# A change to a kernel

A Trainium2 kernel in raw Bass. Each change is traced through the code before it is run; then its result is given, and at the end why.

## The inputs

From the reference program:

~~~python
D_MODEL = 2048
BATCH = 1
SEQ = 256
DEPTH = 1
RET_QK_DIM = 128
RET_V_DIM = 256
RET_HEADS = D_MODEL // RET_V_DIM
RET_QK_WIDTH = RET_HEADS * RET_QK_DIM
RET_WIDTH = RET_HEADS * RET_V_DIM
CHUNK = 128
DIFF_HEAD_DIM = 128
DIFF_V_DIM = 2 * DIFF_HEAD_DIM
DIFF_HEADS = D_MODEL // DIFF_V_DIM
DIFF_QK_WIDTH = DIFF_HEADS * 2 * DIFF_HEAD_DIM
DIFF_WIDTH = DIFF_HEADS * DIFF_V_DIM
Q_BLOCK = 128
ROPE_THETA = 10000.0
NORM_EPS = 1e-6
SUBLN_EPS = 1e-5
SPLIT_SIZES = (RET_QK_WIDTH, RET_QK_WIDTH, RET_WIDTH, RET_WIDTH,
               DIFF_QK_WIDTH, DIFF_QK_WIDTH, DIFF_WIDTH, DIFF_WIDTH,
               D_MODEL, D_MODEL)
SPLIT_POINTS = tuple(int(v) for v in np.cumsum(SPLIT_SIZES)[:-1])
IN_WIDTH = int(sum(SPLIT_SIZES))
kernel_name = 'hybrid_retention_diffattn_gated_block'
_drawn_inputs = setup_inputs
def setup_inputs(seed: int = 0) -> dict:
    key = jax.random.key(seed)
    ks = jax.random.split(key, 12)
    f32 = jnp.float32
    x = jax.random.normal(ks[0], (BATCH, SEQ, D_MODEL), f32)
    norm_w = 1.0 + 0.02 * jax.random.normal(ks[1], (DEPTH, D_MODEL), f32)
    w_in = jax.random.normal(ks[2], (DEPTH, D_MODEL, IN_WIDTH), f32) * D_MODEL ** -0.5
    w_ret_up = jax.random.normal(ks[3], (DEPTH, RET_WIDTH, D_MODEL), f32) * RET_WIDTH ** -0.5
    w_diff_up = jax.random.normal(ks[4], (DEPTH, DIFF_WIDTH, D_MODEL), f32) * DIFF_WIDTH ** -0.5
    w_out = jax.random.normal(ks[5], (DEPTH, D_MODEL, D_MODEL), f32) * D_MODEL ** -0.5
    lambda_q1 = 0.1 * jax.random.normal(ks[6], (DEPTH, DIFF_HEAD_DIM), f32)
    lambda_k1 = 0.1 * jax.random.normal(ks[7], (DEPTH, DIFF_HEAD_DIM), f32)
    lambda_q2 = 0.1 * jax.random.normal(ks[8], (DEPTH, DIFF_HEAD_DIM), f32)
    lambda_k2 = 0.1 * jax.random.normal(ks[9], (DEPTH, DIFF_HEAD_DIM), f32)
    subln_w = 1.0 + 0.02 * jax.random.normal(ks[10], (DEPTH, DIFF_V_DIM), f32)
    final_norm_w = 1.0 + 0.02 * jax.random.normal(ks[11], (D_MODEL,), f32)
    return {'x': x, 'norm_w': norm_w, 'w_in': w_in, 'w_ret_up': w_ret_up,
            'w_diff_up': w_diff_up, 'w_out': w_out, 'lambda_q1': lambda_q1,
            'lambda_k1': lambda_k1, 'lambda_q2': lambda_q2, 'lambda_k2': lambda_k2,
            'subln_w': subln_w, 'final_norm_w': final_norm_w}
def setup_inputs(seed=0):
    import zlib
    import numpy as np
    out = dict(_drawn_inputs(seed))
    spreads = {}
    factors = {'norm_w': 3.48,
     'lambda_q1': 30.988,
     'lambda_q2': 4.15,
     'lambda_k2': 5.648,
     'subln_w': 22.432,
     'final_norm_w': 8.457,
     'lambda_k1': 2.671}
    for name, (base, spread) in spreads.items():
        noise = np.random.default_rng([zlib.crc32(name.encode()), seed]).standard_normal(out[name].shape)
        drawn = base * np.exp(spread * noise) if base else spread * noise
        out[name] = jnp.asarray(drawn.astype(out[name].dtype))
    for name, factor in factors.items():
        out[name] = (out[name] * factor).astype(out[name].dtype)
    return out
~~~

## The kernel

This version passes the check below. Parts that the changes do not touch are left out, as marked.

~~~python
from contextlib import ExitStack
import numpy as np
import concourse.bass as bass
from concourse import mybir
P = 128
F32 = mybir.dt.float32
F32R = mybir.dt.float32r
ALU = mybir.AluOpType
ACT = mybir.ActivationFunctionType
AX_X = mybir.AxisListType.X
TOKENS, D = 256, 2048
BLOCKS = TOKENS // P
KT = D // P
COLS = 512
KU = 2
UNITS = KT // KU
RING = 4
AHEAD = 3
GROUPS_D = D // COLS
HALF = COLS // 2
QK = 128
V = 256
HEADS = D // V
# ... lines 24 to 30 left out
RET_ITS, RET_G = 2, 6
DIFF_ITS, DIFF_G = 4, 4
RET_UNITS, DIFF_UNITS = RET_G * UNITS, DIFF_G * UNITS
D_UNITS = GROUPS_D * UNITS
U_RET = 0
U_RET_GATE = U_RET + RET_ITS * RET_UNITS
U_UP = U_RET_GATE + D_UNITS
U_DIFF = U_UP + D_UNITS
U_DIFF_GATE = U_DIFF + DIFF_ITS * DIFF_UNITS
U_TAIL = U_DIFF_GATE + D_UNITS
U_OUT = U_TAIL + D_UNITS
U_END = U_OUT + D_UNITS
PAIR_COLS = 2 * COLS
PAIRED = (U_RET_GATE, U_UP, U_DIFF_GATE, U_OUT)
PAIRED_FIRST = (G_RET, 0, G_DIFF, 0)
RET_GATE, UP, DIFF_GATE, OUT = range(4)
PAIR_GROUPS = D // PAIR_COLS
SEVEN_AT = (2, 5)
N_SEVEN = len(SEVEN_AT)
SUMS = 4
# ... lines 51 to 58 left out
FIRST = UNITS - AHEAD
HALVED = 4
ROTATE_Q, ROTATE_K = 13, 17
DIFF_ROTATE_Q, DIFF_ROTATE_K = 10, 16
SQUARE = 32
STRIPS = P // SQUARE
# ... lines 65 to 70 stand in the diff
        yield g, 0
    for u in range(1, UNITS // 2):
        for g in range(2):
            yield g, u
    for g in range(2):
        for u in range(UNITS // 2, UNITS):
# ... lines 77 to 80 left out
X_PAIR_AT = {ORDER.index((0, j)): j for j in range(UNITS)}
def unit_at(n):
    return ORDER[n] if n < len(ORDER) else (n // UNITS, n % UNITS)
def paired(n):
    for phase, first in enumerate(PAIRED):
        if first <= n < first + PAIR_GROUPS * KT:
            return phase * PAIR_GROUPS + (n - first) // KT, (n - first) % KT
# ... lines 88 to 93 stand in the diff
    return (j + 1) * UNITS + (late if j == GROUPS_D - 1 else u)
def pair_banks(group):
    lower, upper = (4, 5, 0, 1), (2, 3, 6, 7)
    return (lower, upper) if group in (0, 2, 4, 7) else (upper, lower)
def phase_of(group):
    return group // PAIR_GROUPS
def first_group(phase):
    return phase * PAIR_GROUPS
LAST_GROUP = first_group(OUT) + PAIR_GROUPS - 1
# ... lines 103 to 106 left out
    for it in range(RET_ITS):
        for first, step in ((RQ, COLS), (RK, COLS), (RZ, 2 * COLS), (RZ + COLS, 2 * COLS), (RV, 2 * COLS),
                            (RV + COLS, 2 * COLS)):
            yield "in", it * step + first
    for name, first in (("in", G_RET), ("ret_up", 0)):
        for j in range(GROUPS_D):
            yield name, first + j * COLS
    for it in range(DIFF_ITS):
        for first in (DQ, DK, DZ, DV):
            yield "in", it * COLS + first
    for name, first in (("in", G_DIFF), ("diff_up", 0), ("out", 0)):
        for j in range(GROUPS_D):
            yield name, first + j * COLS
def ret_low(it, j):
    return it * 3 + (1 + j)
def ret_high(it, j):
    return it * 4 + (1 + j)
def diff_q(it):
    return 1 + it
def diff_kv(it, j):
    return ret_low(RET_ITS, 0) + it * 2 + j
def diff_z(it):
    return ret_low(RET_ITS, 0) + it
def diff_high(it, j):
    return ret_high(RET_ITS, 0) + it * 3 + j
# ... lines 132 to 137 left out
def diff_turns(it, j):
    return RET_ITS * 4 + it * 4 + j
def tail_turns(j):
    return RET_ITS * 4 + DIFF_ITS * 4 + j
def build(nc, x, x_t, norm_w, w_in, w_ret_up, w_diff_up, w_out, lambda_q1, lambda_k1, lambda_q2,
# ... lines 143 to 146 left out
    with ExitStack() as ctx:
# ... lines 148 to 170 left out
        rot = sb("rot", [P, 2, COLS])
# ... lines 172 to 176 left out
        lam_dot = sb("lam_dot", [P, 2])
        lam_exp = sb("lam_exp", [P, 2])
# ... lines 179 to 216 left out
        drained = [sem(f"drained{b}") for b in range(8)]
# ... lines 218 to 224 left out
        lam_step = sem("lam_step")
        sub_ready = sem("sub_ready")
        neg_lam_ready = sem("neg_lam_ready")
# ... lines 228 to 252 left out
        mt_lo_ready = sem("mt_lo_ready")
# ... lines 254 to 262 left out
        sevens_done = sem("sevens_done")
        own_filled = sem("own_filled")
        own_drained = sem("own_drained")
        first_copied = sem("first_copied")
# ... lines 267 to 270 left out
        mt_hi_ready = sem("mt_hi_ready")
# ... lines 272 to 324 left out
        def weight_sums(group):
            first = (group % PAIR_GROUPS) * PAIR_COLS
# ... lines 327 to 344 left out
        def own_full(eng, group, i):
            if i < SUMS - 1:
                eng.wait_ge(own_filled, (SUMS - 1) * group + i + 1)
            else:
                eng.wait_ge(units_done, PAIRED[phase_of(group)] + (group % PAIR_GROUPS + 1) * KT + RING)
# ... lines 350 to 358 left out
        def _(sp):
            def load_unit(w, n, u, col):
# ... lines 361 to 371 left out
                elif paired(n)[0] is not None:
                    group, k = paired(n)
                    first = PAIRED_FIRST[phase_of(group)] + (group % PAIR_GROUPS) * PAIR_COLS
# ... lines 375 to 389 left out
            def turn_head(m, event, head):
                if head >= 2:
                    sp.wait_ge(ot_lo_ready, head - 1)
                turn(m % 2, event, rot[:, m % 2, :].rearrange("p (i e) -> p i e", i=STRIPS), P)
# ... lines 394 to 396 left out
            for turn_of in range(len(groups)):
                for n in range(turn_of * UNITS, (turn_of + 1) * UNITS):
                    g, u = unit_at(n)
                    name, col = groups[g]
                    for it in range(RET_ITS):
                        s = n - TURN_LAG - U_RET - it * RET_UNITS
                        if s in (ROTATE_Q, ROTATE_Q + 1):
# ... lines 404 to 411 stand in the diff
                        if s in (DIFF_ROTATE_Q, DIFF_ROTATE_Q + 1):
                            turn_left(s - DIFF_ROTATE_Q, diff_turns(it, 0))
                        if s in (DIFF_ROTATE_K, DIFF_ROTATE_K + 1):
# ... lines 415 to 422 stand in the diff
                        load_x_t(sp, n - 4, 2)
                    load_unit(weight[name], n, u, col)
                    if n == U_TAIL + 9:
                        sp.wait_ge(gates_ready, 2 * SUMS * PAIR_GROUPS)
# ... lines 427 to 443 left out
                    if n == 34:
                        sp.dma_start(sub08[:, :], subln_w.broadcast_to([P, V])).then_inc(tables_landed, 16)
# ... lines 446 to 517 left out
        def _(act):
# ... lines 519 to 528 left out
            def round_sums(group, u):
                count = sevens_before(group, u)
                act.wait_ge(weight_sums_ready, count + 1)
                if count:
                    act.wait_ge(sevens_done, count)
                if group in (first_group(RET_GATE), first_group(DIFF_GATE)) and u == SEVEN_AT[0]:
                    for b in range(BLOCKS):
                        act.wait_ge(filled[6 + b], (ret_high(RET_ITS, 0) if group == 0 else diff_high(DIFF_ITS, 0)))
                act.activation(v_hi[:, :, :], weight_sums(group)[:, :, :], ACT.Copy).then_inc(sum_hi_ready, 1)
            def round_token_sums(phase, a):
                act.wait_ge(sums_ready, N_SEVEN * phase + a + 1)
                if phase == RET_GATE:
                    act.wait_ge(filled[7], ret_high(RET_ITS - 1, 1) + 1)
                elif phase == DIFF_GATE:
                    act.wait_ge(filled[7], diff_high(DIFF_ITS - 1, 1) + 1)
                else:
                    act.wait_ge(sevens_done, first_group(phase) * N_SEVEN - N_SEVEN + a + 1)
                act.activation(xsum_hi[:, a, :, :], xsum(phase, a), ACT.Copy).then_inc(sums_hi_ready, 1)
            def gates(group):
                dst = mixed if phase_of(group) == RET_GATE else gate
                for i in range(SUMS):
                    b, j = pair_blocks(group)[i]
                    act.wait_ge(own_drained, SUMS * group + i + 1)
                    act.activation(dst[:, b, j * COLS:(j + 1) * COLS], shared_part(group, i), ACT.Sigmoid,
                                   scale=x_rstd[:, b:b + 1]).then_inc(gates_ready, 1)
            def copy_first(group):
                act.wait_ge(sevens_done, N_SEVEN * (group + 1))
                act.activation(shared_part(group, 0), bank[pair_banks(group)[1][0]][:, :], ACT.Copy).then_inc(first_copied, 1)
            def split_hi(n, u):
                s = u % RING
                group, k = paired(n)
                if group is not None and k // KU in SEVEN_AT:
# ... lines 561 to 574 stand in the diff
                group_done(n_last)
                for b in range(BLOCKS):
                    act.activation(zs[:, b, half * COLS:(half + 1) * COLS], bank[banks + b][:, :], ACT.Sigmoid,
                                   scale=x_rstd[:, b:b + 1]) \
                       .then_inc(z_sigmoid, 1)
            def read_v(n_last, banks, half):
# ... lines 581 to 593 left out
            def round_strips(dst, strips, b, event, ready):
                act.wait_ge(turned[b], TURN * (event + 1))
                act.activation(rows_of(dst, b), by_heads(strips), ACT.Copy).then_inc(ready, 1)
# ... lines 597 to 642 left out
            def ret_step(it, s):
                n0 = U_RET + it * RET_UNITS
# ... lines 645 to 659 left out
                if s in (36, 37):
                    for m in range(2):
                        act.wait_ge(drained[6 + m], ret_high(it, 1) + 1)
                    read_keys_hi(s - 36, scores_t(s - 36), keys_hi(s - 36))
                if s in (46, 47):
                    act.wait_ge(filled[6 + s - 46], ret_high(it, 2) + 1)
# ... lines 666 to 677 left out
            def diff_step(it, s):
                n0 = U_DIFF + it * DIFF_UNITS
# ... lines 680 to 682 left out
                if s in (DIFF_ROTATE_Q + 4, DIFF_ROTATE_Q + 5):
                    b = s - (DIFF_ROTATE_Q + 4)
                    round_strips(left_hi, left_strips(b), b, diff_turns(it, 0), left_hi_ready)
                if s == DIFF_ROTATE_Q + 6:
                    copy_left(0)
                if s in (DIFF_ROTATE_K + 4, DIFF_ROTATE_K + 5):
                    b = s - (DIFF_ROTATE_K + 4)
# ... lines 690 to 695 stand in the diff
                        last = act.activation(p, p, ACT.Exp, bias=neg_max[:, a, j:j + 1],
                                              accum_out=row_sum[:, a, j:j + 1])
                    last.then_inc(exp_done, 1)
                if s == 27:
                    sigmoid_z(n0 + 23, 0, 0)
                if s == 31:
                    for a in range(2):
                        act.wait_ge(turned[a], TURN * (diff_turns(it, 2) + 1))
# ... lines 704 to 709 left out
            def read_mt_hi(j, half):
                for b in range(BLOCKS):
                    act.wait_ge(merged_turned[b], TURN * (j + 1))
                k = 4 * j + 2 * half
                act.activation(by_strips(xt_hi[:, k:k + 2, :]), mixed_t(half), ACT.Copy) \
                   .then_inc(mt_hi_ready, 1)
            def square_h(e):
                group, i = e // SUMS, e % SUMS
                b, j = pair_blocks(group)[i]
                act.wait_ge(h_ready, e + 1)
                if e:
# ... lines 721 to 729 stand in the diff
            def square_last(i):
                e = SUMS + i
                b, j = pair_blocks(PAIR_GROUPS - 1)[i]
                own_full(act, LAST_GROUP, i)
                act.wait_ge(h_squared, e)
                act.activation(junk[:, e % 2, :], bank[pair_banks(LAST_GROUP)[0][i]][:, :], ACT.Square,
                               accum_out=h_ss[:, b, j:j + 1]).then_inc(h_squared, 1)
            def scale_h(b):
                act.wait_ge(h_weighted, SUMS)
                act.wait_ge(h_row_step[b], 3)
                for c in (0, 1):
                    y = mixed[:, b, c * COLS:(c + 1) * COLS]
                    act.activation(y, y, ACT.Copy, scale=h_rstd[:, b:b + 1]).then_inc(y_early, 1)
# ... lines 743 to 749 stand in the diff
                for it in range(DIFF_ITS):
                    diff_step(it, q - U_DIFF - it * DIFF_UNITS)
                for phase in range(len(PAIRED)):
# ... lines 753 to 780 stand in the diff
            scale_h(0)
            square_last(3)
            scale_h(1)
            act.wait_ge(y_early, (GROUPS_D // 2) * BLOCKS)
            act.dma_start(out[P:2 * P, COLS:2 * COLS], mixed[:, 1, COLS:2 * COLS]).then_inc(stored, 16)
        @block.vector
        def _(dve):
            dve.sem_inc(units_split, 2 * RING)
            for b in range(8):
                dve.sem_inc(drained[b], 1)
            def sum_weights(n, group, u):
                s, count = n % RING, sevens_before(group, u)
                for i in range(2):
                    dve.wait_ge(raw_landed[s + i], (n - s) * 4 + 16)
                b12, b22, b21 = KU * s, KU * s + 2, KU * s + 3
                if count:
                    dve.wait_ge(sum_lo_ready, count)
                dve.tensor_tensor(weight_sums(group)[:, 0, :].rearrange("p (a n) -> p a n", a=2), raw_blocks[:, b12 + 1:b12 + 3, :],
                                  raw_blocks[:, b12:b12 + 1, :].broadcast_to([P, 2, COLS]), ALU.subtract) \
                   .then_inc(weight_sums_step, 1)
                dve.wait_ge(weight_sums_step, 2 * count + 1)
                dve.tensor_tensor(weight_sum(group, 2), raw_blocks[:, b22, :], weight_sum(group, 0), ALU.add).then_inc(weight_sums_step, 1)
                dve.wait_ge(weight_sums_step, 2 * count + 2)
                dve.tensor_tensor(weight_sum(group, 3), raw_blocks[:, b21, :], weight_sum(group, 2), ALU.subtract) \
                   .then_inc(weight_sums_ready, 1)
# ... lines 806 to 811 left out
            def rest_of_sums(group, u):
                dve.wait_ge(sum_hi_ready, sevens_before(group, u) + 1)
                dve.tensor_tensor(v_lo[:, :, :], weight_sums(group)[:, :, :], v_hi[:, :, :].bitcast(F32), ALU.subtract).then_inc(sum_lo_ready, 1)
            def sum_tokens(phase, a, hi, lo):
                count, tiles = N_SEVEN * phase + a, slice(KU * SEVEN_AT[a], KU * (SEVEN_AT[a] + 1))
                both, sums = whole(phase, a), xsum(phase, a)
                if phase == UP:
                    dve.wait_ge(ot_lo_ready, SEVEN_AT[a] + 1)
                if phase == OUT:
                    dve.wait_ge(mt_lo_ready, SEVEN_AT[a] + 1)
                dve.tensor_tensor(both, hi[:, tiles, :].bitcast(F32), lo[:, tiles, :].bitcast(F32), ALU.add) \
                   .then_inc(reads_joined, 1)
                dve.wait_ge(reads_joined, count + 1)
# ... lines 825 to 829 left out
                dve.wait_ge(sums_step, 2 * count + 1)
                dve.scalar_tensor_tensor(out=sums[:, 1, :], in0=sums[:, 0, :], scalar=-1.0, in1=a11,
                                         op0=ALU.mult, op1=ALU.subtract).then_inc(sums_step, 1)
                dve.wait_ge(sums_step, 2 * count + 2)
                dve.tensor_tensor(sums[:, 3, :], a12, sums[:, 1, :], ALU.subtract).then_inc(sums_ready, 1)
            def rest_of_token_sums(phase, a):
                dve.wait_ge(sums_hi_ready, N_SEVEN * phase + a + 1)
# ... lines 837 to 847 left out
                dve.tensor_tensor(parts[3], parts[2], bank[b5][:, :], ALU.add)
                dve.tensor_tensor(parts[1], parts[1], bank[b5][:, :], ALU.add).then_inc(shared_drained, 1)
# ... lines 850 to 870 stand in the diff
                if event:
                    dve.wait_ge(turned[slot], TURN * min(event, tail_turns(0)))
# ... lines 873 to 878 left out
            def rotate(kind, r, banks, uses, b, event):
# ... lines 880 to 890 left out
                dve.tensor_tensor(rot[:, 1, :].rearrange("p (m s d) -> p m s d", s=2, d=64),
                                  src[:, :].rearrange("p (m s d) -> p m s d", s=2, d=64)[:, :, ::-1, :],
                                  sin, ALU.mult).then_inc(drained[banks + b], 1)
                dve.wait_ge(rot_parts, r + 1)
                dve.wait_ge(drained[banks + b], uses + 1)
# ... lines 896 to 898 left out
            def read_v_lo(count, banks, half):
                for b in range(BLOCKS):
                    cols = slice(half * COLS, (half + 1) * COLS)
                    dve.wait_ge(v_hi_ready, count + (b + 1))
                    dve.scalar_tensor_tensor(out=v_lo[:, b, cols], in0=bank[banks + b][:, :], scalar=x_rstd[:, b:b + 1],
                                             in1=v_hi[:, b, cols].bitcast(F32), op0=ALU.mult, op1=ALU.subtract) \
                       .then_inc(drained[banks + b], 1)
            def read_keys_lo(count, src, hi, dst):
                dve.wait_ge(keys_hi_ready, count + 1)
                dve.tensor_tensor(dst, src, hi.bitcast(F32), ALU.subtract).then_inc(keys_lo_ready, 1)
            def strips_rest(dst, hi, strips, b, hi_ready, count, ready):
                dve.wait_ge(hi_ready, count + 1)
                dve.tensor_tensor(rows_of(dst, b), by_heads(strips), rows_of(hi, b).bitcast(F32), ALU.subtract) \
                   .then_inc(ready, 1)
# ... lines 913 to 918 left out
            def norm_head(m, head, zcol, uses, event):
                src = bank[6 + m % 2]
                dve.wait_ge(rstd_ready, head + 1)
                for b in range(BLOCKS):
                    last = dve.scalar_tensor_tensor(
                        out=normed[:, m % 2, :, b, :], in0=src[:, b * V:(b + 1) * V].rearrange("p (e t) -> p e t", t=P),
                        scalar=rstd[:, m % 2, b:b + 1], in1=zs[:, b, zcol:zcol + V].rearrange("p (e t) -> p e t", t=P),
                        op0=ALU.mult, op1=ALU.mult)
                last.then_inc(drained[6 + m % 2], 1)
                dve.wait_ge(drained[6 + m % 2], uses + 1)
                turn_squares(m % 2, event, normed[:, m % 2, :, :, :].rearrange("p e b t -> p (e b t)"), P, True, False)
            def read_ot_lo(m, head, count):
                dve.wait_ge(ot_hi_ready, count + 1)
                lo = ot_lo[:, head * 2:head * 2 + 2, :].rearrange("p k (b i r) -> p (k b) i r", b=BLOCKS, i=STRIPS)
                hi = ot_hi[:, head * 2:head * 2 + 2, :].rearrange("p k (b i r) -> p (k b) i r", b=BLOCKS, i=STRIPS)
                dve.tensor_tensor(lo, head_t(m), hi.bitcast(F32), ALU.subtract) \
                   .then_inc(ot_lo_ready, 1)
# ... lines 936 to 966 left out
            def ret_step(it, s):
                n0 = U_RET + it * RET_UNITS
# ... lines 969 to 984 left out
                for m in {25: (0, 1), 28: (2, 3)}.get(s, ()):
# ... lines 986 to 988 left out
                    dve.wait_ge(filled[6 + m % 2], ret_high(it, m // 2) + 1)
                    head = decay_sb[:, it * 4 + m, :]
                    dve.tensor_tensor(scores_t(m)[:, 0:2 * P], src[:, 0:2 * P], head, ALU.mult)
                    dve.tensor_tensor(scores_t(m)[:, 2 * P:3 * P], src[:, 2 * P:3 * P], head[:, 0:P], ALU.mult) \
                       .then_inc(drained[6 + m % 2], 1)
# ... lines 994 to 1000 left out
                    read_v_lo(it * 4, 0, 0)
                if s in (47, 48):
# ... lines 1003 to 1017 stand in the diff
                    last = dve.tensor_tensor_reduce(out=lam_row(4 + i), in0=lam_row(2 * i), in1=lam_row(2 * i + 1), scale=1.0,
                                                    scalar=0.0, op0=ALU.mult, op1=ALU.add, accum_out=lam_dot[:, i:i + 1])
                last.then_inc(lam_step, 1)
                dve.wait_ge(tables_landed, 16 * 2)
                dve.tensor_scalar(sub08[:, :], sub08[:, :], 1.0 - LAM_INIT, None, ALU.mult).then_inc(sub_ready, 1)
            def lambda_whole():
                dve.wait_ge(lam_step, 2)
                dve.scalar_tensor_tensor(out=neg_lam[:, :], in0=lam_exp[:, 1:2], scalar=-LAM_INIT, in1=lam_exp[:, 0:1],
                                         op0=ALU.add, op1=ALU.subtract).then_inc(neg_lam_ready, 1)
# ... lines 1027 to 1031 left out
            def merge_ret(group, i):
# ... lines 1033 to 1036 left out
                dve.wait_ge(own_drained, SUMS * group + i + 1)
                cols = slice(j * COLS, (j + 1) * COLS)
                dve.wait_ge(gates_ready, SUMS * PAIR_GROUPS)
                dve.tensor_tensor(mixed[:, b, cols], mixed[:, b, cols], part, ALU.mult)
            def diff_step(it, s):
                n0 = U_DIFF + it * DIFF_UNITS
# ... lines 1043 to 1045 left out
                if s == DIFF_ROTATE_Q:
                    dve.wait_ge(rope_ready, 2 * BLOCKS)
                    dve.wait_ge(ot_lo_ready, HEADS + 2 * it)
# ... lines 1049 to 1062 left out
                if s in (23, 25):
                    a = (s - 23) // 2
                    for src, keys, c0, j0 in ((6, 2 * P, 0, 0), (7, P, 4 * P, 2)):
                        dve.wait_ge(filled[src], diff_high(it, a) + 1)
# ... lines 1067 to 1073 left out
                        last.then_inc(drained[src], 1)
                    dve.wait_ge(drained[6], diff_high(it, a) + 1)
                    dve.wait_ge(drained[7], diff_high(it, a) + 1)
# ... lines 1077 to 1082 stand in the diff
                    dve.wait_ge(exp_done, it * 2 + (a + 1))
                    dve.reciprocal(inv_sum[:, a, :], row_sum[:, a, :]).then_inc(comb_step, 1)
# ... lines 1085 to 1099 left out
                    turn_squares(a, diff_turns(it, 2), attn_of(a), 3 * SQUARE, False, False)
                if s == 29:
                    gate_z(it * 2 + 4 * RET_ITS, 0, 0, 0)
                if s == 32:
                    for a in range(2):
# ... lines 1105 to 1114 stand in the diff
                dve.wait_ge(gates_ready, 2 * SUMS * PAIR_GROUPS)
                banks = tail_banks(j)
                for b in range(BLOCKS):
                    dve.tensor_tensor(gate[:, b, cols], gate[:, b, cols], bank[banks + b][:, :], ALU.mult) \
                       .then_inc(drained[banks + b], 1)
            def add_diff(j):
                cols = slice(j * COLS, (j + 1) * COLS)
                banks = tail_banks(j)
                for b in range(BLOCKS):
                    dve.wait_ge(drained[banks + b], tail_low(j) + 1)
# ... lines 1125 to 1132 left out
            def read_mt_lo(j, half):
                dve.wait_ge(mt_hi_ready, 2 * j + half + 1)
                k = 4 * j + 2 * half
                dve.tensor_tensor(by_strips(xt_lo[:, k:k + 2, :]), mixed_t(half),
                                  by_strips(xt_hi[:, k:k + 2, :]).bitcast(F32),
                                  ALU.subtract).then_inc(mt_lo_ready, 1)
# ... lines 1139 to 1152 left out
                dve.wait_ge(h_ready, i + 1)
                dve.tensor_tensor(mixed[:, b, cols], gate[:, b, cols], final_w[:, cols], ALU.mult).then_inc(h_weighted, 1)
            for q in range(FIRST, U_END):
# ... lines 1156 to 1181 stand in the diff
                            sum_tokens(phase, a, *((xt_hi, xt_lo), (ot_hi, ot_lo), (xt_hi, xt_lo), (xt_hi, xt_lo))[phase])
                        if q == REST_AT[phase][a]:
                            rest_of_token_sums(phase, a)
                    for p in range(PAIR_GROUPS):
                        group, s = first_group(phase) + p, q - PAIRED[phase] - p * KT
                        if s == KT - AHEAD:
                            join_shared(group)
                        for i in range(SUMS):
                            if s == (KT - 2 if i < SUMS - 1 else KT - 1):
                                if phase in (RET_GATE, DIFF_GATE):
                                    gate_own(group, i)
                                if phase == UP:
                                    merge_ret(group, i)
                                if group == first_group(OUT):
                                    add_own(group, i)
# ... lines 1197 to 1202 stand in the diff
                dve.wait_ge(h_row_step[b], step)
            def scale_last(i):
                cols = slice(pair_blocks(group)[i][1] * COLS, (pair_blocks(group)[i][1] + 1) * COLS)
# ... lines 1206 to 1214 left out
            dve.wait_ge(h_squared, SUMS)
# ... lines 1216 to 1221 left out
            dve.wait_ge(h_squared, SUMS + 1)
            add_square(0, j + 1, h_most, h_more, 1)
            dve.wait_ge(h_squared, SUMS + 2)
            add_square(0, j, h_more, h_ms, 2)
            dve.wait_ge(h_row_step[0], 3)
            scale_h(0, j)
            scale_h(0, j + 1)
            dve.wait_ge(h_squared, SUMS + 3)
# ... lines 1230 to 1237 stand in the diff
        def _(pe):
            pe.wait_ge(ones_ready, 1)
# ... lines 1240 to 1244 left out
            def start_group(banks, uses):
                for b in range(BLOCKS):
                    pe.wait_ge(drained[banks + b], uses)
# ... lines 1248 to 1309 left out
            def seven_by_weights(n, k, own, shared, t_hi, t_lo):
                u = k // KU
                a, first, last = SEVEN_AT.index(u), u == SEVEN_AT[0], u == SEVEN_AT[-1]
# ... lines 1313 to 1318 left out
                by_weight(shared[0], tile_of(t_hi, k, 0), tile_of(t_lo, k, 0), hi_blocks[:, b11, :], lo_blocks[:, b11, :],
                          first, last).then_inc(units_done, KU)
            def seven_by_sums(group, k, own, shared, t_hi, t_lo):
                u = k // KU
                a, first, last = SEVEN_AT.index(u), u == SEVEN_AT[0], u == SEVEN_AT[-1]
                pe.wait_ge(sum_lo_ready, sevens_before(group, u) + 1)
# ... lines 1325 to 1330 stand in the diff
            def keys_by_v(dst, a, x, b, v_col, start, stop):
                hi, lo = keys_hi(a)[:, x * P:(x + 1) * P], keys_lo(a)[:, x * P:(x + 1) * P]
                cols = slice(v_col, v_col + V)
# ... lines 1334 to 1345 left out
            def ret_products(it, s):
                if s in (24, 27):
                    for m in range(2 * (s // 27), 2 * (s // 27) + 2):
                        pe.wait_ge(right_lo_ready, BLOCKS * (it + 1))
                        pe.wait_ge(left_lo_ready, BLOCKS * (it + 1))
                        pe.wait_ge(drained[6 + m % 2], ret_high(it, m // 2))
# ... lines 1352 to 1356 left out
                if s in (43, 50):
                    for m in range(2 * (s // 50), 2 * (s // 50) + 2):
                        for b in range(BLOCKS):
                            pe.wait_ge(drained[2 * (m // 2) + b], ret_low(it, 3))
                        pe.wait_ge(drained[6 + m % 2], ret_high(it, 2 + m // 2))
# ... lines 1362 to 1364 left out
            def diff_products(it, s):
                if s in (22, 24):
                    a = (s - 22) // 2
                    pe.wait_ge(left_lo_ready, BLOCKS * (RET_ITS + it + 1))
                    pe.wait_ge(left_whole_ready, RET_ITS + it + 1)
                    pe.wait_ge(right_lo_ready, BLOCKS * (RET_ITS + it + 1))
                    for b in range(BLOCKS):
                        pe.wait_ge(drained[6 + b], diff_high(it, a))
# ... lines 1373 to 1379 left out
                if s == 34:
                    for a in range(2):
                        for b in range(BLOCKS):
                            pe.wait_ge(drained[2 + b], diff_kv(it, 2))
                        pe.wait_ge(keys_lo_ready, it * 2 + (4 * RET_ITS + a + 1))
                        pe.wait_ge(drained[6 + a], diff_high(it, 2))
# ... lines 1386 to 1392 left out
            def own_free(group):
                own = pair_banks(group)[0]
                if group == first_group(RET_GATE):
                    for bk in own[2:]:
                        pe.wait_ge(drained[bk], ret_low(RET_ITS, 0))
                elif group == first_group(DIFF_GATE):
                    for bk in own[:2]:
                        pe.wait_ge(drained[bk], diff_q(DIFF_ITS))
                    for bk in own[2:]:
                        pe.wait_ge(drained[bk], diff_z(DIFF_ITS))
                elif phase_of(group) == OUT:
                    pe.wait_ge(x_in_banks, SUMS * (group - first_group(OUT) + 1))
# ... lines 1405 to 1419 stand in the diff
                elif group == LAST_GROUP:
                    pe.wait_ge(h_ready, SUMS)
                else:
                    pe.wait_ge(own_drained, SUMS * group)
            def pair_group(group, t_hi, t_lo, ready, count):
                n0 = PAIRED[phase_of(group)] + (group % PAIR_GROUPS) * KT
                own, shared = pair_banks(group)
                joined = group == LAST_GROUP
                by_bank = 2 * KU if joined else KU
                pe.wait_ge(ready, count - KU)
                own_free(group)
                for k in range(KT - by_bank):
                    if k // KU in SEVEN_AT:
                        if k % KU:
# ... lines 1434 to 1453 stand in the diff
                for group in range(first_group(phase), first_group(phase) + PAIR_GROUPS):
                    pair_group(group, t_hi, t_lo, ready, count)
            for it in range(RET_ITS):
                n0 = U_RET + it * RET_UNITS
                for s in range(RET_UNITS):
                    g, u = unit_at(s) if it == 0 else (s // UNITS, s % UNITS)
# ... lines 1460 to 1466 left out
            for it in range(DIFF_ITS):
                n0 = U_DIFF + it * DIFF_UNITS
                for s in range(DIFF_UNITS):
                    g, u = s // UNITS, s % UNITS
                    banks = (4, 2, 0, 2)[g]
                    if it == 0 and s == 0:
                        pe.wait_ge(first_copied, first_group(DIFF_GATE))
                        pe.wait_ge(shared_drained, first_group(DIFF_GATE))
                    if it == 0 and s == UNITS:
                        pe.wait_ge(own_drained, SUMS * first_group(DIFF_GATE))
# ... lines 1477 to 1481 left out
            for s in range(GROUPS_D * UNITS):
                g, u = s // UNITS, s % UNITS
                banks = tail_banks(g)
                if s == 0:
                    pe.wait_ge(first_copied, first_group(OUT))
                    pe.wait_ge(shared_drained, first_group(OUT))
                if u == 0:
                    start_group(banks, tail_low(g))
                if g == 0 and u in (0, 6):
                    pe.wait_ge(ot_lo_ready, 2 * HEADS - 2 + 2 * (u // 6))
# ... lines 1492 to 1495 left out
def shape_constants():
    f = np.float32
    pos = np.arange(TOKENS, dtype=f)
    half = QK // 2
# ... lines 1500 to 1537 left out
~~~

## The check

Each version is built for the chip and then run in the instruction-level simulator with its race detector on. The run must end, and the outputs must be finite and agree with the reference within bounds. A version can fail by a data race, a semaphore race, a deadlock, NaN or inf, wrong values, a read of memory that it has not written, or a refusal by the build. The simulator fills memory that was never written with NaN and refuses most reads of bytes that still belong to an earlier tile.

## Change 1, to the kernel above

~~~diff
--- before.py
+++ after.py
@@ -65,6 +65,7 @@
 TURN = 16 * STRIPS
 WARM_UPS = 8
 TURN_LAG = AHEAD + RING + 1
+LAMBDA_AT = U_RET + 43
 X_AGAIN_AT = (U_TAIL + 20, U_TAIL + 28, U_OUT + 17, U_OUT + 18)
 def first_order():
     for g in range(3):
@@ -88,6 +89,18 @@
     return None, None
 def sums_first(n):
     return n >= U_OUT + KT + KU * SEVEN_AT[-1]
+def starts_seven(n):
+    group, k = paired(n)
+    return group is not None and k % KU == 0 and k // KU in SEVEN_AT
+def sums_behind(n):
+    group, k = paired(n)
+    if group is None:
+        return None
+    for u in SEVEN_AT:
+        late = group in (first_group(RET_GATE), first_group(DIFF_GATE)) and u == SEVEN_AT[0]
+        if k == KU * (u + 1) + (1 if late else 0):
+            return u
+    return None
 def sevens_before(group, u):
     return group * N_SEVEN + SEVEN_AT.index(u)
 def tail_step(j, u, late):
@@ -404,8 +417,8 @@
                             turn_right(s - ROTATE_Q, ret_turns(it, 0))
                         if s in (ROTATE_K, ROTATE_K + 1):
                             turn_left(s - ROTATE_K, ret_turns(it, 1))
-                        if s in (45, 46, 52, 53):
-                            m = {45: 0, 46: 1, 52: 2, 53: 3}[s]
+                        if s in (45, 46, 51, 52):
+                            m = {45: 0, 46: 1, 51: 2, 52: 3}[s]
                             turn_head(m, ret_turns(it, 2 + m // 2), it * 4 + m)
                     for it in range(DIFF_ITS):
                         s = n - TURN_LAG - U_DIFF - it * DIFF_UNITS
@@ -415,8 +428,8 @@
                             turn_right(s - DIFF_ROTATE_K, diff_turns(it, 1))
                         if s in (26, 28):
                             turn_attn((s - 26) // 2, diff_turns(it, 2))
-                        if s in (36, 37):
-                            turn_head(s - 36, diff_turns(it, 3), it * 2 + (HEADS + s - 36))
+                        if s in (35, 36):
+                            turn_head(s - 35, diff_turns(it, 3), it * 2 + (HEADS + s - 35))
                     if n in (3, 5, 7):
                         load_x_t(sp, n // 2, 1)
                     if n in (8, 10):
@@ -561,14 +574,14 @@
                     if k % KU == 0:
                         round_seven(n, group, k // KU)
                     return
-                sums_behind = group is not None and k % KU == 0 and k // KU - 1 in SEVEN_AT
-                if sums_behind and sums_first(n):
-                    round_sums(group, k // KU - 1)
+                behind = sums_behind(n)
+                if behind is not None and sums_first(n):
+                    round_sums(group, behind)
                 act.wait_ge(units_done, n + 1)
                 act.wait_ge(raw_landed[s], (n - s) * 4 + 16)
                 act.activation(w_hi[:, s, :, :], raw[:, s, :, :], ACT.Copy).then_inc(hi_ready, 1)
-                if sums_behind and not sums_first(n):
-                    round_sums(group, k // KU - 1)
+                if behind is not None and not sums_first(n):
+                    round_sums(group, behind)
             def group_done(n_last):
                 act.wait_ge(units_done, n_last + (RING + 1))
             def sigmoid_z(n_last, banks, half):
@@ -690,6 +703,9 @@
                     round_strips(right_hi, right_strips(b), b, diff_turns(it, 1), right_hi_ready)
                 if s in (24, 26):
                     a = (s - 24) // 2
+                    if it == 0 and a == 0:
+                        act.wait_ge(lam_step, 1)
+                        act.activation(lam_exp[:, :], lam_dot[:, :], ACT.Exp).then_inc(lam_step, 1)
                     act.wait_ge(neg_max_ready, it * 2 + (a + 1))
                     for j, (c0, c1) in enumerate(((0, 256), (256, 512), (512, 640), (640, 768))):
                         p = probs[:, a * 6 * P + c0:a * 6 * P + c1]
@@ -721,9 +737,9 @@
                     act.wait_ge(h_squared, e)
                 act.activation(junk[:, e % 2, :], gate[:, b, j * COLS:(j + 1) * COLS], ACT.Square,
                                accum_out=h_ss[:, b, j:j + 1]).then_inc(h_squared, 1)
-            def x_to_banks(group):
+            def x_to_banks(group, which):
                 act.wait_ge(x_again[group % PAIR_GROUPS], 16 * 2)
-                for i in range(SUMS):
+                for i in which:
                     b, j = pair_blocks(group)[i]
                     act.activation(bank[pair_banks(group)[0][i]][:, :], gate[:, b, j * COLS:(j + 1) * COLS], ACT.Copy) \
                        .then_inc(x_in_banks, 1)
@@ -743,7 +759,7 @@
             for q in range(FIRST, U_END):
                 if q + AHEAD in X_PAIR_AT:
                     xt_hi_pair(X_PAIR_AT[q + AHEAD])
-                if q + AHEAD < U_END:
+                if q + AHEAD < U_END and not starts_seven(q + AHEAD):
                     split_hi(q + AHEAD, (q + AHEAD) % UNITS)
                 for it in range(RET_ITS):
                     ret_step(it, q - U_RET - it * RET_UNITS)
@@ -753,28 +769,27 @@
                     for a in range(N_SEVEN):
                         if q == ROUND_AT[phase][a]:
                             round_token_sums(phase, a)
-                if q == U_UP:
-                    act.wait_ge(lam_step, 1)
-                    act.activation(lam_exp[:, :], lam_dot[:, :], ACT.Exp).then_inc(lam_step, 1)
                 for j in range(GROUPS_D):
-                    if q == U_TAIL + tail_step(j, 5, 10):
-                        read_mt_hi(j, 0)
-                        read_mt_hi(j, 1)
+                    for half in range(2):
+                        if q == U_TAIL + tail_step(j, 5, 7 + 3 * half):
+                            read_mt_hi(j, half)
                 for phase in range(len(PAIRED)):
                     for p in range(PAIR_GROUPS):
                         s = q - PAIRED[phase] - p * KT
                         if s == KT - AHEAD:
                             copy_first(first_group(phase) + p)
-                        if phase in (RET_GATE, DIFF_GATE) and s == KT + 1:
+                        if phase in (RET_GATE, DIFF_GATE) and s == KT:
                             gates(first_group(phase) + p)
-                if q == U_OUT - 1:
+                if q in (U_OUT - 6, U_OUT - 5):
                     act.wait_ge(own_drained, SUMS * first_group(OUT))
-                    x_to_banks(first_group(OUT))
+                    x_to_banks(first_group(OUT), range(0, 2) if q == U_OUT - 6 else range(2, SUMS))
                 if q == U_OUT + KT - 2:
                     act.wait_ge(shared_drained, LAST_GROUP)
-                    x_to_banks(LAST_GROUP)
+                    x_to_banks(LAST_GROUP, range(SUMS))
                 if q - U_OUT - KT in (2, 3, 4, 5):
                     square_h(q - U_OUT - KT - 2)
+                if q + AHEAD < U_END and starts_seven(q + AHEAD):
+                    split_hi(q + AHEAD, (q + AHEAD) % UNITS)
             square_h(SUMS)
             square_h(SUMS + 1)
             square_last(2)
@@ -850,21 +865,19 @@
             def split_lo(n, u):
                 s = u % RING
                 group, k = paired(n)
-                ahead, k_ahead = paired(n + 1)
-                if ahead is not None and k_ahead % KU == 0 and k_ahead // KU in SEVEN_AT:
-                    sum_weights(n + 1, ahead, k_ahead // KU)
                 if group is not None and k // KU in SEVEN_AT:
                     if k % KU == 0:
+                        sum_weights(n, group, k // KU)
                         rest_of_seven(n, group, k // KU)
                     return
-                sums_behind = group is not None and k % KU == 0 and k // KU - 1 in SEVEN_AT
-                if sums_behind and sums_first(n):
-                    rest_of_sums(group, k // KU - 1)
+                behind = sums_behind(n)
+                if behind is not None and sums_first(n):
+                    rest_of_sums(group, behind)
                 dve.wait_ge(hi_ready, n + 1)
                 dve.tensor_tensor(w_lo[:, s, :, :], raw[:, s, :, :], w_hi[:, s, :, :].bitcast(F32), ALU.subtract) \
                    .then_inc(units_split, 2)
-                if sums_behind and not sums_first(n):
-                    rest_of_sums(group, k // KU - 1)
+                if behind is not None and not sums_first(n):
+                    rest_of_sums(group, behind)
             def group_done(n_last):
                 dve.wait_ge(units_done, n_last + (RING + 1))
             def turn_squares(slot, event, src, size, mixed_up, words_apart):
@@ -1003,15 +1016,15 @@
                     read_keys_lo(it * 4 + (2 + s - 47), scores_t(s - 45), keys_hi(s - 47), keys_lo(s - 47))
                 if s == 49:
                     read_v_lo(it * 4 + 2, 2, 1)
-                if s in (45, 46, 52, 53):
-                    m = {45: 0, 46: 1, 52: 2, 53: 3}[s]
-                    if s in (45, 52):
+                if s in (50, 51, 57, 58):
+                    m = {50: 0, 51: 1, 57: 2, 58: 3}[s]
+                    read_ot_lo(m, it * 4 + m, it * 4 + m)
+                if s in (45, 46, 51, 52):
+                    m = {45: 0, 46: 1, 51: 2, 52: 3}[s]
+                    if s in (45, 51):
                         for b in range(BLOCKS):
                             dve.wait_ge(drained[2 * (m // 2) + b], ret_low(it, 1) + 1)
                     norm_head(m, it * 4 + m, m * V, ret_high(it, 2 + m // 2), ret_turns(it, 2 + m // 2))
-                if s in (50, 51, 57, 58):
-                    m = {50: 0, 51: 1, 57: 2, 58: 3}[s]
-                    read_ot_lo(m, it * 4 + m, it * 4 + m)
             def lambda_dots():
                 dve.wait_ge(lambda_landed, 16 * 4)
                 for i in range(2):
@@ -1077,6 +1090,8 @@
                     dve.tensor_scalar(neg_max[:, a, :], row_max[:, a, :], -1.0, None, ALU.mult) \
                        .then_inc(neg_max_ready, 1)
                 if s in (26, 28):
+                    if it == 0 and s == 26:
+                        lambda_whole()
                     a = (s - 26) // 2
                     step = it * 8 + 4 * a
                     p = probs[:, a * 6 * P:(a + 1) * 6 * P]
@@ -1105,10 +1120,10 @@
                         read_keys_lo(it * 2 + (4 * RET_ITS + a), attn_strips(a), key_rows(keys_hi(a)), key_rows(keys_lo(a)))
                 if s == 33:
                     read_v_lo(it * 2 + 4 * RET_ITS, 2, 0)
-                if s in (36, 37):
-                    if s == 36:
+                if s in (35, 36):
+                    if s == 35:
                         dve.wait_ge(z_weighted, it * 2 + 2)
-                    norm_head(s - 36, it * 2 + (HEADS + s - 36), (s - 36) * V, diff_high(it, 2), diff_turns(it, 3))
+                    norm_head(s - 35, it * 2 + (HEADS + s - 35), (s - 35) * V, diff_high(it, 2), diff_turns(it, 3))
             def merge_diff(j):
                 group_done(U_TAIL + (j + 1) * UNITS - 1)
                 cols = slice(j * COLS, (j + 1) * COLS)
@@ -1156,26 +1171,24 @@
                 if q + AHEAD in X_PAIR_AT:
                     for k in range(KU * X_PAIR_AT[q + AHEAD], KU * (X_PAIR_AT[q + AHEAD] + 1)):
                         xt_lo_tile(k)
-                if q + AHEAD < U_END:
+                if q + AHEAD < U_END and not starts_seven(q + AHEAD):
                     split_lo(q + AHEAD, (q + AHEAD) % UNITS)
                 for it in range(RET_ITS):
                     ret_step(it, q - U_RET - it * RET_UNITS)
-                if q == U_UP:
+                if q == LAMBDA_AT:
                     lambda_dots()
-                if q == U_UP + 2:
-                    lambda_whole()
                 for it in range(DIFF_ITS):
                     diff_step(it, q - U_DIFF - it * DIFF_UNITS)
                 for j in range(GROUPS_D):
                     if q == U_TAIL + tail_step(j, 0, 0):
                         merge_diff(j)
-                    if q == U_TAIL + tail_step(j, 0, 4):
+                    if q == U_TAIL + tail_step(j, 0, 2):
                         add_diff(j)
-                    if q == U_TAIL + tail_step(j, 1, 5):
+                    if q == U_TAIL + tail_step(j, 1, 2):
                         turn_mixed(j)
-                    if q == U_TAIL + tail_step(j, 5, 10):
-                        read_mt_lo(j, 0)
-                        read_mt_lo(j, 1)
+                    for half in range(2):
+                        if q == U_TAIL + tail_step(j, 5, 7 + 3 * half):
+                            read_mt_lo(j, half)
                 for phase in range(len(PAIRED)):
                     for a in range(N_SEVEN):
                         if q == SUMS_AT[phase][a]:
@@ -1197,6 +1210,8 @@
                 if q - U_OUT - KT in (4, 5):
                     for i in range(2):
                         weigh(2 * (q - U_OUT - KT - 4) + i)
+                if q + AHEAD < U_END and starts_seven(q + AHEAD):
+                    split_lo(q + AHEAD, (q + AHEAD) % UNITS)
             def add_square(b, slot, src, dst, step):
                 dve.tensor_scalar(dst[:, b:b + 1], h_ss[:, b, slot:slot + 1], 1.0 / D, src[:, b:b + 1], ALU.mult, ALU.add) \
                    .then_inc(h_row_step[b], 1)
@@ -1230,8 +1245,8 @@
             add_square(1, j + 1, h_most, h_more, 1)
             dve.wait_ge(h_squared, SUMS + 4)
             add_square(1, j, h_more, h_ms, 2)
+            own_full(dve, group, 3)
             dve.wait_ge(h_row_step[1], 3)
-            own_full(dve, group, 3)
             scale_last(3)
             scale_last(2)
         @block.tensor
@@ -1325,6 +1340,8 @@
                 by_weight(own[2], tile_of(t_hi, k + 1, 1), tile_of(t_lo, k + 1, 1), wsum_hi[:, 3, :], wsum_lo[:, 3, :], False, False,
                           phase_of(group) == OUT)
                 for bk, x_sum_at, w_sum_at in ((shared[1], 0, 0), (shared[2], 1, 2), (shared[3], 2, 1)):
+                    if first and bk >= 6 and group in (first_group(RET_GATE), first_group(DIFF_GATE)):
+                        pe.wait_ge(drained[bk], ret_high(RET_ITS, 0) if group == first_group(RET_GATE) else diff_high(DIFF_ITS, 0))
                     mm = by_weight(bk, xsum_hi[:, a, x_sum_at, :], xsum_lo[:, a, x_sum_at, :], wsum_hi[:, w_sum_at, :],
                                    wsum_lo[:, w_sum_at, :], first, last)
                 mm.then_inc(sevens_done, 1)
@@ -1405,15 +1422,11 @@
                 else:
                     pe.wait_ge(first_copied, group)
                     pe.wait_ge(shared_drained, group)
-            def shared_free(group, late):
+            def shared_free(group):
                 shared = pair_banks(group)[1]
                 if group in (first_group(RET_GATE), first_group(DIFF_GATE)):
-                    low, high = (ret_low(RET_ITS, 0), ret_high(RET_ITS, 0)) if group == first_group(RET_GATE) \
-                        else (diff_kv(DIFF_ITS, 0), diff_high(DIFF_ITS, 0))
-                    for bk in shared[2:] if late else shared[:2]:
-                        pe.wait_ge(drained[bk], high if late else low)
-                elif late:
-                    return
+                    for bk in shared[:2]:
+                        pe.wait_ge(drained[bk], ret_low(RET_ITS, 0) if group == first_group(RET_GATE) else diff_kv(DIFF_ITS, 0))
                 elif group == first_group(OUT):
                     for bk in shared:
                         pe.wait_ge(drained[bk], tail_low(GROUPS_D if bk >= 4 else GROUPS_D + 1))
@@ -1434,20 +1447,19 @@
                             continue
                         pe.wait_ge(sums_lo_ready, N_SEVEN * phase_of(group) + SEVEN_AT.index(k // KU) + 1)
                         if k // KU == SEVEN_AT[0]:
-                            shared_free(group, False)
+                            shared_free(group)
                         seven_by_weights(n0 + k, k, own, shared, t_hi, t_lo)
                         if joined and k // KU == SEVEN_AT[-1]:
                             seven_by_sums(group, k, own, shared, t_hi, t_lo)
                         continue
                     if k == KT - 2 * KU:
-                        pe.wait_ge(ready, count)
+                        pe.wait_ge(ready, count - KU // 2 if phase_of(group) == OUT else count)
                     pair_unit(n0 + k, k, own, t_hi, t_lo)
                     small_products(n0 + k)
-                    if k % KU == 0 and k // KU - 1 in SEVEN_AT:
-                        if k // KU - 1 == SEVEN_AT[0]:
-                            shared_free(group, True)
-                        seven_by_sums(group, k - KU, own, shared, t_hi, t_lo)
-                if joined:
+                    behind = sums_behind(n0 + k)
+                    if behind is not None:
+                        seven_by_sums(group, KU * behind, own, shared, t_hi, t_lo)
+                if phase_of(group) == OUT:
                     pe.wait_ge(ready, count)
                 pair_last(n0 + KT - by_bank, by_bank, own, t_hi, t_lo)
             def paired_phase(phase, t_hi, t_lo, ready, count):
~~~

### Trace

1. The diff, in order.
- `LAMBDA_AT`, `starts_seven`, `sums_behind`: new indices; the first retention-gate and diff-gate sevens get their sums one unit later.
- SP `turn_head`: s 52, 53 become 51, 52; diff 36, 37 become 35, 36.
- ACT `split_hi`: uses `behind`; `lam_exp` moves into `diff_step`; `x_to_banks` takes `which`; a seven's split goes to the end of its step; `read_mt_hi`, `gates`, `x_to_banks` come earlier.
- DVE `split_lo`: `sum_weights` joins the seven's own unit. Head norms, lambda, `add_diff`, `turn_mixed`, `read_mt_lo` move; the split goes last. `own_full` swaps with a wait.
- PE: `shared_free(…, True)` goes; waits on banks 6 and 7 enter `seven_by_sums`; the `ready` waits change.

2. Which units move? RING 4, KU 2, SEVEN_AT (2, 5): sevens start at k=4 and k=10, so their splits come at the end of steps k=1 and k=7. `sums_behind` returns 2 at k=6 and 5 at k=12; for groups 0 and 4 it returns 2 at k=7. Each seven gets exactly one match. In groups 0 and 4, k=6 gives nothing and k=7 one. Outside the last group, the three engines call the same function, so trips agree.

3. Can `sum_weights` overwrite sums in use? For count=1 it waits `sum_lo_ready, count`, incremented by `rest_of_sums` at k=7, in DVE order before the k=10 split. That increment itself followed `sum_hi_ready`, so ACT's read is over. `raw_landed` is waited for s and s+1. SP's load of unit n+1 needs only the slot of n-3. ACT's `round_sums` waits `weight_sums_ready, count+1`, produced at k=4 or 10 and consumed at 6, 7 or 12. This handshake holds.

4. Late sums in group 0. PE fills banks 6 and 7 for the last retention heads at s=50, which is gate k=2; `norm_head` drains them at s=51, 52, k=3 and 4. `pair_banks(0)` gives shared (2,3,6,7), so `bk >= 6` catches shared[2] and shared[3], waiting `ret_high(2,0)`=9. The drains reach `ret_high(1,3)+1`=9. For group 4 the wait is `diff_high(2,0)`=15 and the drain `diff_high(1,2)+1`=15, at k=3 and 4. PE reaches the wait at k=7. Banks 2 and 3 keep `shared_free`, and the removed late branch is thus replaced.

5. Does `v_hi` get overwritten while heads read it? `round_sums` waits `filled[6+b]` at 9 or 15, the last products reading v. The condition names group 0 or 4 with u==2, still true at k=7. The next overwrite waits `sevens_done, count`.

6. Seven order against a cycle in the last group. At PE k=10 the joined case calls `seven_by_sums` at once. ACT and DVE do the seven at the end of step k=7, then at step k=9 split k=12 with `sums_first` true (n ≥ U_OUT+16+10), rounding before `units_done`. Steps 7 to 9 hold no printed wait on PE beyond older units, so PE is released.

7. Earlier head norms. DVE `norm_head(2)` at s=51 waits `rstd_ready, head+1`. PE supplies products at s=50. The statistics steps are in left-out lines; if a DVE part stood at s=52 the queue would block itself. Nothing printed shows that. The first heads run 43 to 45, the later ones now 50 to 51 and 34 to 35, a tighter lag. This stays an open risk.

8. SP side: `turn_head(2)` at n-8=51 waits `ot_lo_ready, head-1`, meaning head 0, which DVE reads at s=50, before `norm_head(2)`. Head 3 at SP s=52 needs head 1, DVE s=51. `read_ot_lo(1)` now precedes `norm_head(2)` there; it needs the turn of head 1, sent by SP at n=54. SP at n=59 needs DVE at s=51, whose splits reach only unit 54. No circle. Diff heads: s=35 waits `z_weighted, it*2+2`; `gate_z` stands at s=29.

9. Lambda. DVE's `lambda_dots` at step 43 waits `lambda_landed` 64 and `tables_landed` 32. `sub08` is sent by SP at n=34, ahead. The lambda loads and `lam_row` are left out, so their position and aliasing are not visible. `lam_step`: dots make 1, ACT at diff s=24 waits 1 and makes 2, DVE at s=26 waits 2. ACT at 24 does not need DVE's 26 work. `lambda_whole` precedes the rest of the s=26 block; `neg_lam` has a single writer.

10. `gates` at s=KT instead of KT+1: waits `own_drained, SUMS*group+i+1`. DVE does i=3 at s=15 after `own_full`, which needs the group's 16 units done; both splitters had them at step 12. The next seven starts at s=17. For p=1 this falls on the next phase's unit 0, with nothing needed from it.

11. `x_to_banks` at U_OUT-6 and U_OUT-5. Own of group 6 is (2,3,6,7). Group 5's own banks are these too; `own_drained` ≥ 24 covers all earlier owns. Does the tail use them? `tail_banks` is left out, but `shared_free` for group 6 waits `tail_low` on exactly (4,5,0,1), which indicates the tail lives there. `x_again` needs the DMA of n=U_TAIL+28. ACT at step 26 has already split unit 29, whose load SP issues later than that point, so the DMA is on its way. `range(0,2)` plus `range(2,4)` gives four increments, and PE waits four.

12. Mixed tiles. For j<3, `tail_step` gives 5 for both halves, unchanged. For j=3, half 0 is at U_OUT+7 and half 1 at U_OUT+10. `mt_lo_ready` reaches 7 with tiles 12, 13 and 8 with 14, 15. PE in group 6 waits count-1=7 at k=12, uses 12 and 13, then waits 8 before `pair_last`. Group 7 ends its loop at k=11 and waits 8 before its last four. The counts match the tiles, given 8 increments.

13. Can U_OUT+7 block? ACT waits `merged_turned` at 4 turns. DVE's `add_diff(3)` and then `turn_mixed(3)` run at U_OUT+2, after `merge_diff(3)` at U_OUT. The turn's issue point is left out. With ACT and DVE both having split through unit 9 and unit 10 held back, raw slots let SP load through n=13. If the turn stood on SP at DVE step plus TURN_LAG, that gives 10 or 13, both reachable; a place behind a load past n=13 would hang. The printed lines show no such place.

14. Ending: `own_full(dve, group, 3)` before the `h_row_step[1]` wait only swaps two waits. PE needs neither, and ACT's `square_last(3)` is independent.

15. Weighing. No printed line breaks an order or a count. The riskiest new access is PE's sum write to banks 6 and 7, closed by `pe.wait_ge(drained[bk], ret_high(RET_ITS, 0) …)`. The remaining danger is a hang from left-out positions: head statistics, the merged turn, the lambda load. The forecast is a pass, with a deadlock as the main alternative.

Verdict before the run: it passes the check (chance of passing: 77 in 100).

### Result

The version failed with a data race.

~~~text
RaceCondition: Single-core race (core 0)
WRITE(rot) without proper synchronization with prior op READ(rot) which is DVE instruction #946, but this WRITE is only synchronized with DVE instructions through #944.
Prior Instruction I-4837 : DVE TensorTensor wait:S[mt_hi_ready]>=8 out=[dt.float32r@xt_lo_set+3584:[[4096, 128], [1, 512]]] in=[dt.float32@rot_set+64:[[1024, 128], [32, 2], [128, 8], [1, 32]], dt.float32@xt_hi_set+3584:[[4096, 128], [1, 512]]] op=AluOpType.subtract  update:S[mt_lo_ready]++1
Current Instruction I-2800 : ACT Activation wait:S[sevens_done]>=14 out=[dt.float32@rot_set:[[1024, 128], [1, 512]]] in=[dt.float32@bank4_set:[[512, 128], [1, 512]], 0, 1, 0] func=ActivationFunctionType.Copy  update:S[first_copied]++1
~~~

## Trying a fix

The DVE read is `read_mt_lo(3, 1)` at U_OUT+10: it waits `mt_hi_ready` 2*3+1+1 = 8, reads `mixed_t(1)` in `rot` and raises `mt_lo_ready`. The ACT write is `copy_first(6)` at U_OUT+13, waiting `sevens_done` 2*(6+1) = 14. Formerly PE waited `ready, count` (8) at k=12, before the sums product that makes `sevens_done` 14, so that count implied the DVE read was over. The change lowers this wait to `count - KU // 2` = 7, and 8 is waited for only after the loop. Step 12 checked the tiles, not the reuse of `rot`. The repair must put the copy after `mt_lo_ready` 8. A wait in `copy_first` for group 6 does that and keeps the later PE wait. Group 7's copy follows in ACT order; the `ready` wait changed in the OUT phase only.

~~~diff
--- before.py
+++ after.py
@@ -566,4 +566,6 @@
                                    scale=x_rstd[:, b:b + 1]).then_inc(gates_ready, 1)
             def copy_first(group):
+                if group == first_group(OUT):
+                    act.wait_ge(mt_lo_ready, 2 * GROUPS_D)
                 act.wait_ge(sevens_done, N_SEVEN * (group + 1))
                 act.activation(shared_part(group, 0), bank[pair_banks(group)[1][0]][:, :], ACT.Copy).then_inc(first_copied, 1)
~~~

The eighth increment of `mt_lo_ready` comes from the very read that races, so the copy then follows it. DVE makes it at U_OUT+10 and needs only `mt_hi_ready` 8, which ACT raises at its own U_OUT+10, three steps before the copy, so no circle is visible. The count ends at 8 and no memory is added. The remaining danger is a second race that the first hid, likely around left-out users of `rot` or in the last group. Chance of passing: 85 in 100.

The patched version passed the check.

The pass confirms that the added wait closes the race and exposes no other; the patched version was not run on a chip. It cures the fault and gives up only ACT's freedom to copy before DVE's last read. The forecast's "needs only `mt_hi_ready` 8" is false: `dve.wait_ge(hi_ready, n + 1)`, for unit 13, precedes that read in its step.

## Why change 1 failed

The rule is that storage may be rewritten only by an instruction ordered after its last reader. `copy_first` had no such wait of its own. What protected it was PE's wait for the full `ready` count before the `seven_by_sums` at k = 12.

The chip is exposed too. The Trainium skill's architecture overview says engines run in parallel and synchronize only through semaphores, so the copy may overwrite strips DVE is still reading. How often it would do so was not measured.

The trace in hindsight. Step 12 went wrong in what it took as enough. It found that PE "waits count-1=7 at k=12" and closed with "The counts match the tiles". That checks PE's own operands and assumes that no other engine relied on the stronger wait.

No step visited `copy_first`. The diff shows it unchanged, in context, at `s == KT - AHEAD`. Its printed body waits only for `sevens_done`. The exact aliasing sits in left-out lines, but `turn_head` shows `rot` used as turning space, and `copy_first` and `gates` show `shared_part(group, i)` as storage that holds results group by group. That was enough to raise the question.

Step 9 was also weak. "`neg_lam` has a single writer" does not show that a later DVE instruction sees the value: the Trainium skill's VectorE page says the DRAIN does not make a same-engine read-after-write safe. The reader's lines are left out and may hold a wait. The patched version passed with nothing added there, so the check did not need it; the point should have stayed open.

Step 15 named the sum write to banks 6 and 7 as the riskiest new access and a deadlock as the main alternative, but the run failed with a race on `rot`. Step 4 gives two false values: `DIFF_ITS` is 4, so the wait for group 4 is `diff_high(4, 0)` = 21 and the last drain is `diff_high(3, 2) + 1` = 21, not 15. Step 5 repeats the slip: `filled[6 + b]` is waited for at 9 or 21. The wait and the drain still match, so the slip hid no fault. The retention values of step 4 and the bank numbers of steps 4 and 11 hold.

To carry over. When a wait is lowered or moved later, list every semaphore that engine increments between the old and new places, and check each waiter on those, and whatever waits on it in turn, for buffers reused on the strength of the old wait.
